# A change to a kernel

A Trainium2 kernel in Tile. Each change is traced through the code before it is run; then its result is given, and at the end why.

## The inputs

From the reference program:

~~~python
D_MODEL = 2048
BATCH = 1
SEQ = 512
DEPTH = 2
DEC_BATCH = 1
DEC_SEQ = 64
PAST_LEN = 128
CHUNK = 64
N_EVEN = (DEPTH + 1) // 2
N_ODD = DEPTH // 2
A_HEADS = 8
A_HEAD_DIM = 128
A_WIDTH = A_HEADS * A_HEAD_DIM
IDX_HEADS = 16
IDX_DIM = 64
IDX_W_SCALE = (IDX_HEADS * IDX_DIM) ** -0.5
TOPK_MAX = 256
A_QBLOCK = 32
N_BUCKETS = 32
MAX_DISTANCE = 128
B_HEAD_DIM = 64
B_WIDTH = D_MODEL
B_HEADS = B_WIDTH // B_HEAD_DIM
B_GROUPS = 4
B_HPG = B_HEADS // B_GROUPS
B_STATE = 128
CONV_W = 4
B_CONV_DIM = B_WIDTH + 2 * B_GROUPS * B_STATE
DT_MIN = 1e-3
DT_MAX = 1e-1
C_HEADS = 16
Q_LORA = 512
KV_LORA = 512
QK_NOPE = 128
QK_ROPE = 64
V_DIM = 128
C_WIDTH = C_HEADS * V_DIM
ROPE_THETA = 10000.0
MLA_SCALE = (QK_NOPE + QK_ROPE) ** -0.5
C_QBLOCK = 128
ALPHA = (2 * DEPTH) ** 0.25
BETA = (8 * DEPTH) ** -0.25
EPS = 1e-5
SPLIT0 = (A_WIDTH, A_WIDTH, A_WIDTH, A_WIDTH, IDX_HEADS * IDX_DIM, IDX_DIM, IDX_HEADS, B_WIDTH, B_CONV_DIM, B_HEADS)
W_IN0 = sum(SPLIT0)
~~~

The reference program's inputs, by name, type and shape:

~~~text
x_prompt: float32 [1, 512, 2048]
x_sample: float32 [1, 64, 2048]
cache_a_k: float32 [1, 1, 128, 8, 128]
cache_a_v: float32 [1, 1, 128, 8, 128]
cache_a_kidx: float32 [1, 1, 128, 64]
state_b_conv: float32 [1, 1, 3, 3072]
state_b_ssm: float32 [1, 1, 32, 64, 128]
cache_c_latent: float32 [1, 1, 128, 512]
cache_c_krope: float32 [1, 1, 128, 64]
t5_bias: float32 [32, 8]
w_in0: float32 [1, 2048, 10352]
w_out0: float32 [1, 3072, 2048]
conv_w: float32 [1, 4, 3072]
conv_b: float32 [1, 3072]
dt_bias: float32 [1, 32]
a_log: float32 [1, 32]
d_skip: float32 [1, 32]
ssm_norm_w: float32 [1, 2048]
ln0_g: float32 [1, 2048]
ln0_b: float32 [1, 2048]
w_in1: float32 [1, 2048, 3136]
q_norm_w: float32 [1, 512]
kv_norm_w: float32 [1, 512]
w_uq: float32 [1, 512, 3072]
w_ukv: float32 [1, 512, 4096]
w_out1: float32 [1, 2048, 2048]
ln1_g: float32 [1, 2048]
ln1_b: float32 [1, 2048]
~~~

## The kernel

This version passes the check below. Parts that the changes do not touch are left out, as marked.

~~~python
import math
from contextlib import ExitStack
import numpy as np
import concourse.bass as bass
import concourse.tile as tile
from concourse import mybir
from concourse._compat import with_exitstack
import concourse._compat as _compat
def _warn_once_fixed(msg, *args, **kwargs):
    kwargs.pop("level", None)
    pass
_compat.warn_once_per_call_stack = _warn_once_fixed
# ... lines 13 to 22 left out
OP = mybir.AluOpType
AX = mybir.AxisListType
PSUM = bass.MemoryType.PSUM
DRAM = bass.MemoryType.DRAM
T = 576
TP = 512
TS = 64
HALF = 288
# ... lines 31 to 45 left out
GC = G_D + 16
# ... lines 47 to 56 left out
def tile_step(ctx, tc, io, units, n_units):
    nc = tc.nc
    V, A, PL, PE, SP = nc.vector, nc.scalar, nc.gpsimd, nc.tensor, nc.sync
    gp = ctx.enter_context(tc.tile_pool(name="gp", bufs=1))
    wp = ctx.enter_context(tc.tile_pool(name="wp", bufs=4))
    xp = ctx.enter_context(tc.tile_pool(name="xp", bufs=1))
    sm = ctx.enter_context(tc.tile_pool(name="sm", bufs=4))
    pp = ctx.enter_context(tc.tile_pool(name="pp", bufs=2, space=PSUM))
    dp = ctx.enter_context(tc.tile_pool(name="dp", bufs=1, space=DRAM))
    mixs = dp.tile([24, 128, T], F32, name="mixs")
    ys = dp.tile([16, 128, T], F32, name="ys")
    gts = dp.tile([16, 128, T], F32, name="gts")
    gsc = dp.tile([8, 128, 640], F32, name="gsc")
# ... lines 70 to 87 stand in the diff
        lo = wp.tile([128, 1024], F32R, name="wlo", tag="wlo")
        parts = [(raw[:, :n], slice(0, n))] if not isinstance(raw, tuple) else [
            (r[:, :512], slice(512 * q, 512 * q + 512)) for q, r in enumerate(raw)]
        for r, c in parts:
            A.copy(hi[:, c], r)
            eng.tensor_sub(lo[:, c], r, hi[:, c].bitcast(F32))
        wts["hi", u], wts["lo", u] = hi, lo
        wts["raw", u] = None
    def w_extra(u, pool):
        w_load(u)
        raw = wts["raw", u]
        hi, lo = (pool.tile([128, 1024], F32R, name=f"x{i}{u}", tag=f"x{i + 2 * (u % 4)}") for i in range(2))
        A.copy(hi, raw)
        V.tensor_sub(lo, raw, hi.bitcast(F32))
# ... lines 102 to 108 stand in the diff
        raw, hi, lo = (wts[a, u] for a in ("raw", "hi", "lo"))
        if load:
            SP.dma_start(raw[:, c], dram_ap(io["wall"], units[u][0] + 256 * q, [[1024, 128], [1, 256]]))
        else:
            A.copy(hi[:, c], raw[:, c])
            V.tensor_sub(lo[:, c], raw[:, c], hi[:, c].bitcast(F32))
    def w_get(u):
        w_split(u)
        w_split(u + 1)
        return wts["hi", u], wts["lo", u]
    def w_ahead(u):
        w_split(u + 2)
        w_load(u + 3)
        w_load(u + 4)
    bg = []
    width = [2]
    def spawn(g):
        bg.append(g)
        return g
    def tick(n=1):
        for _ in range(n):
            for g in list(bg[:width[0]]):
                try:
                    next(g)
                except StopIteration:
                    bg.remove(g)
    def drain():
        while bg:
            tick()
    ucur = [0]
    def take():
        ucur[0] += 1
        return ucur[0] - 1
    def mm3(out, hi, lo, xh, xl, start, stop):
        for a, b, s in ((hi, xh, 0), (hi, xl, 1), (lo, xh, 2)):
            for hf in range(2):
                PE.matmul(out(hf), a, b(hf), start=start and s == 0, stop=stop and s == 2)
    def psd():
        return pp.tile([128, 2, 512], F32, name="pd", tag="d")
    def pss():
        return pp.tile([128, 512], F32, name="ps", tag="s")
    def pst():
        return pp.tile([128, 512], F32, name="pt", tag="t")
    def dense_block(mv, nk, post, m=128, mid=None):
        ps = psd()
        for u8 in range(nk // 8):
            u = take()
            hi, lo = w_get(u)
            if mid is not None and u8 == 1:
                mid()
            for q in range(2):
                for kk in range(4 * q, 4 * q + 4):
                    k = u8 * 8 + kk
                    xh, xl = mv(k)
                    mm3(lambda hf: ps[:m, hf, :HALF], hi[:, kk * 128:kk * 128 + m], lo[:, kk * 128:kk * 128 + m],
                        lambda hf: xh[:, hf * HALF:(hf + 1) * HALF], lambda hf: xl[:, hf * HALF:(hf + 1) * HALF],
                        k == 0, k == nk - 1)
                if q == 0:
                    w_ahead(u)
                else:
                    wts["hi", u] = wts["lo", u] = None
                if not (q == 1 and u8 == nk // 8 - 1):
                    tick()
        post(ps)
        tick()
    def dense_pair(mv, nk, posts, pre=None, every=2):
        pss_ = [psd(), psd()]
        for u8 in range(nk // 8):
            us = [take(), take()]
            ww = []
            for u in us:
                w_split(u)
                ww.append((wts["hi", u], wts["lo", u]))
            w_load(us[1] + 1)
            for kk in range(8):
# ... lines 184 to 186 left out
                xh, xl = mv(k)
                for ps, (hi, lo) in zip(pss_, ww):
                    mm3(lambda hf: ps[:, hf, :HALF], hi[:, kk * 128:kk * 128 + 128], lo[:, kk * 128:kk * 128 + 128],
                        lambda hf: xh[:, hf * HALF:(hf + 1) * HALF], lambda hf: xl[:, hf * HALF:(hf + 1) * HALF],
                        k == 0, k == nk - 1)
                if kk == 0:
                    w_split(us[1] + 1)
                    w_load(us[1] + 2)
                if (kk + 1) % every == 0 and k < nk - 1:
                    tick()
            for u in us:
                wts["hi", u] = wts["lo", u] = None
        for ps, post in zip(pss_, posts):
            post(ps)
            tick()
    def ev(ps):
        return ps[:, :, :HALF]
    def two(ap):
        return ap.rearrange("p (h n) -> p h n", h=2)
    cg = gp.tile([128, GC], F32, name="cg")
    ident = cg[:, G_ID:G_ID + 128]
    onecol = cg[:, G_ONE:G_ONE + 1]
    def stat_rows(srcs, count, ln, c0, n, outs, early=False, fill=()):
        tiles = [(c, min(128, c0 + n - c)) for c in range(c0, c0 + n, 128)]
        w = len(tiles)
        p = pst()
        for j, s in enumerate(srcs):
            for i, (c, m) in enumerate(tiles):
# ... lines 215 to 217 left out
        fill = list(fill)
        st = sm.tile([128, 6, 8], F32, name="st", tag="st", bufs=2)
        ns = len(srcs)
        V.tensor_scalar(st[:, 0:ns, 0:w], p[:, 0:16].rearrange("p (a b) -> p a b", b=8)[:, :ns, 0:w],
                        1.0 / count, None, op0=OP.mult)
        x, r, t = st[:, 5, 0:w], st[:, 3, 0:w], st[:, 4, 0:w]
        mean, nm = st[:, 0, 0:w], st[:, 2, 0:w]
        def spread(v, o):
            p1 = pss()
            p2 = pst() if n > 512 else None
            for i, (c, m) in enumerate(tiles):
                d = p1[:, c - c0:c - c0 + m] if i < 4 else p2[:, :m]
                PE.matmul(d, v[:, i:i + 1].to_broadcast([128, 128]), ident[:, 128 - m:], start=True, stop=True)
            k = min(n, 512)
            A.copy(o[:, c0:c0 + k], p1[:, :k])
            if n > 512:
                V.tensor_copy(o[:, c0 + 512:c0 + n], p2[:, :n - 512])
        if ln:
            V.tensor_scalar(nm, mean, -1.0, None, op0=OP.mult)
            V.tensor_mul(t, mean, mean)
            V.scalar_tensor_tensor(x, st[:, 1, 0:w], EPS, t, op0=OP.add, op1=OP.subtract)
        else:
            V.tensor_scalar(x, mean, EPS, None, op0=OP.add)
        V.tensor_scalar(t.bitcast(I32), x.bitcast(I32), 1, None, op0=OP.logical_shift_right)
        V.tensor_scalar(r.bitcast(I32), t.bitcast(I32), -1, 0x5f3759df, op0=OP.mult, op1=OP.add)
        for _ in range(3):
            V.scalar_tensor_tensor(t, r, -0.5, r, op0=OP.mult, op1=OP.mult)
# ... lines 245 to 249 left out
            V.scalar_tensor_tensor(r, t, 1.5, r, op0=OP.add, op1=OP.mult)
# ... lines 251 to 253 left out
        yield lambda d: [PE.matmul(d[:, c - c0:c - c0 + m], nm[:, i:i + 1].to_broadcast([128, 128]),
                                   ident[:, 128 - m:], start=False, stop=i == w - 1) for i, (c, m) in enumerate(tiles)]
# ... lines 256 to 262 left out
    def softmax_parts(big, npt, qk, vn, vs, out):
        S, PT = {}, {}
        for step in range(7):
# ... lines 266 to 268 left out
            if 0 <= j < 5:
                s = S.pop(j)
                p = pst()
                pt = big.tile([128, 512], F32, name="pt", tag="pt", bufs=npt)
                if j < 4:
                    for k in range(j + 1):
                        PE.transpose(p[:, k * 128:(k + 1) * 128], s[:, k * 128:(k + 1) * 128], ident)
                    A.copy(pt[:, 0:(j + 1) * 128], p[:, 0:(j + 1) * 128])
                else:
                    for a in range(2):
                        PE.transpose(p[:96, 128 * a:128 * a + 128], s[:, 96 * a:96 * a + 96], ident)
                    A.copy(pt[:96, 0:128].rearrange("p (a n) -> p a n", n=64),
# ... lines 281 to 283 left out
            if j >= 0:
                pt = PT.pop(j)
# ... lines 286 to 294 left out
    def normalise(s, n, rows_, nm, scale=1.0, src=None):
        sums = sm.tile([128, 2], F32, name="sums", tag="sums")
        A.activation(s[:rows_, :n], (s if src is None else src)[:rows_, :n], AF.Exp, bias=nm[:rows_], scale=scale,
                     accum_out=sums[:rows_, 0:1])
        V.reciprocal(sums[:rows_, 1:2], sums[:rows_, 0:1])
        V.tensor_scalar(s[:rows_, :n], s[:rows_, :n], sums[:rows_, 1:2], None, op0=OP.mult)
    fpool = [tc.alloc_tile_pool(name="fp", bufs=20)]
    lp = tc.alloc_tile_pool(name="lp", bufs=1, side="right")
    def f():
        return fpool[0].tile([128, 584], F32, name="f", tag="f")
    def fr():
        return fpool[0].tile([128, 584], F32R, name="fr", tag="f")
    xh = [xp.tile([128, T], F32R, name=f"xh{k}") for k in range(16)]
    xl = [xp.tile([128, T], F32R, name=f"xl{k}") for k in range(16)]
    cl = lp.tile([128, LC], F32, name="cl")
    xraw = {}
    def x_load(k):
        if k < 16:
            xraw[k] = f()
            SP.dma_start(xraw[k][:, :T], io["xT"][k])
    def x_split(k):
        r = xraw.pop(k)
        A.copy(xh[k], r[:, :T])
        V.tensor_sub(xl[k], r[:, :T], xh[k].bitcast(F32))
# ... lines 319 to 354 left out
        for src, n in ((ikp, 512), (iks, 192)):
# ... lines 356 to 362 left out
    def small_proj(b):
# ... lines 364 to 382 left out
        A.activation(z, z, AF.Exp, scale=-1.0)
        V.tensor_scalar(w, z, 2.0, None, op0=OP.add)
# ... lines 385 to 390 left out
        V.scalar_tensor_tensor(q, q, 1.0, z, op0=OP.add, op1=OP.mult)
        V.tensor_scalar(w, dtx, 0.0, None, op0=OP.max)
        V.scalar_tensor_tensor(dtn, q, 2.0, w, op0=OP.mult, op1=OP.add)
# ... lines 394 to 410 left out
        for a, m in enumerate((cen, tri)):
            p, p2 = pss(), pst()
# ... lines 413 to 464 left out
    def t5_prep():
# ... lines 466 to 476 left out
        for h in range(8):
            p, p2 = pss(), pst()
# ... lines 479 to 489 left out
    mvx = lambda k: (xh[k], xl[k])
    iqs = {}
    def post_iq(j):
        def post(ps):
            if j == 0:
                for i in (1, 2, 3):
                    W[i] = f()
            X_ = []
            for par in range(2):
                x = lp.tile([128, T], F32R, name="iqx", tag="RG"[par], bufs=2)
                a, b = (slice(0, 64), slice(64, 128))[::1 if par == 0 else -1]
                pv = ps[a, :, :HALF]
                A.copy(two(x[a]), pv)
                V.tensor_sub(two(x[b]), pv, two(x[a].bitcast(F32)))
                X_.append(x)
            spawn(idx_pair(j, X_))
            if j == 7:
                spawn(topk())
# ... lines 508 to 517 left out
    dense_pair(mvx, 16, [post_b0, post_iq(0)], pre=pre_x)
# ... lines 519 to 525 left out
    def post_conv(cb, key):
        def post(ps):
            raw = f()
            PL.memset(raw[:, 0:3], 0.0)
            PL.tensor_scalar(raw[:, 515:518], cl[:, L_ST + 3 * cb:L_ST + 3 * cb + 3], 1.0, None, op0=OP.mult)
            A.copy(raw[:, 3:291], ps[:, 0, 0:288])
            A.copy(raw[:, 291:515], ps[:, 1, 0:224])
            A.copy(raw[:, 518:582], ps[:, 1, 224:288])
            PL.tensor_scalar(bco[:, cb, 0, :], raw[:, 512:515], 1.0, None, op0=OP.mult)
            PL.tensor_scalar(bco[:, cb, 1, :], raw[:, 579:582], 1.0, None, op0=OP.mult)
            acc = f()
            a = acc[:, :579]
            w = lambda j: cw[:, 4 * cb + j:4 * cb + j + 1]
            V.tensor_scalar(a, raw[:, 0:579], w(0), cbias[:, cb:cb + 1], op0=OP.mult, op1=OP.add)
            for j in range(1, 4):
                V.scalar_tensor_tensor(a, raw[:, j:j + 579], w(j), a, op0=OP.mult, op1=OP.add)
            A.activation(raw[:, :579], a, AF.Tanh)
            V.scalar_tensor_tensor(raw[:, :579], raw[:, :579], 1.0, a, op0=OP.add, op1=OP.mult)
            X[key] = raw
# ... lines 545 to 548 left out
    def silu_from(ps, dst=None):
        zh, th = f(), f()
        A.activation(two(zh[:, :T]), ev(ps), AF.Copy, scale=0.5)
        A.activation(th[:, :T], zh[:, :T], AF.Tanh)
        V.scalar_tensor_tensor(zh[:, :T], th[:, :T], 1.0, zh[:, :T], op0=OP.add, op1=OP.mult)
        return zh
    def post_z(key):
        def post(ps):
            X[key] = silu_from(ps)
# ... lines 558 to 560 left out
    def ssd(g):
# ... lines 562 to 567 left out
        p, p2 = pss(), pst()
# ... lines 569 to 578 left out
        p, p2 = pss(), pst()
# ... lines 580 to 634 left out
        for j in range(4):
# ... lines 636 to 678 left out
            t1 = lp.tile([128, 448], F32, name="tmp", tag="tmp", bufs=2)
# ... lines 680 to 696 left out
        rb = f()
# ... lines 698 to 719 left out
    def post_a(kind, h):
        def post(ps):
            if kind == "g":
                ATT["g", h] = silu_from(ps)
                return
            t = f()
            A.copy(two(t[:, :T]), ev(ps))
            ATT[kind, h] = t
            if kind == "k":
                SP.dma_start(fo["ak"][h], t[:, :T])
            if kind == "v":
                SP.dma_start(fo["av"][h], t[:, :T])
        return post
    def attn_a(h, ap_):
# ... lines 734 to 748 left out
        p, p2 = pss(), pst()
# ... lines 750 to 752 left out
        def hl(n, tag, bufs=1):
            return [ap_.tile([128, n], F32R, name=tag, tag=tag + x, bufs=bufs) for x in "hl"]
# ... lines 755 to 785 left out
        for step in range(6):
# ... lines 787 to 789 left out
            if j >= 0:
                s = S.pop(j)
                p = pst()
                if j < 4:
# ... lines 794 to 797 left out
                    src = p[:, 0:128 * (j + 1)].rearrange("p (k n) -> p k n", n=128)
# ... lines 799 to 827 left out
    for kind, h in order[:-1]:
        dense_block(mvx, 16, post_a(kind, h))
        if kind == "v":
            if ap_ is None:
                drain()
                lp.release()
                ap_ = tc.alloc_tile_pool(name="apool", bufs=1, side="right", reuse_waits="tile")
            spawn(attn_a(h, ap_))
    ar = []
    arp = []
# ... lines 838 to 842 left out
    def pre_m(k):
        if k == 16:
            drain()
            for i in W:
                W[i] = None
            ap_.release()
            arp.append(tc.alloc_tile_pool(name="arp", bufs=1, side="right", reuse_waits="tile"))
            ar.extend(arp[0].tile([128, T if a < 8 else 704], F32R, name=f"ar{a}") for a in range(16))
# ... lines 851 to 853 left out
    def m_conv(k):
        m_load(k)
        r = mraw.pop(k)
        h, l = mvm(k)
        A.copy(h[:, :T], r[:, :T])
        V.tensor_sub(l[:, :T], r[:, :T], h[:, :T].bitcast(F32))
    def mvm(k):
        return (xh[k], xl[k]) if k < 16 else (ar[k - 16][:, :T], ar[k - 8][:, :T])
    Y, XR = {}, {}
    S12 = []
    def res_load(o, src, tile_=None):
        if o < 16 and o not in XR:
            XR[o] = f() if tile_ is None else tile_
            SP.dma_start(XR[o][:, :T], src[o])
            if src is ys:
                c = G_LN + 16 + o
                A.activation(XR[o][:, :T], XR[o][:, :T], AF.Identity, bias=cg[:, c:c + 1])
    def post_out(o, src):
        def post(ps, c=slice(0, T), eng=PL):
            if o not in Y:
                res_load(o, src)
                Y[o] = f()
            x, y = XR[o], Y[o]
            n = c.stop - c.start
            v = two if n == T else (lambda ap: ap)
            V.scalar_tensor_tensor(v(y[:, c]), v(x[:, c]), ALPHA, ev(ps) if n == T else ps, op0=OP.mult, op1=OP.add)
            if not S12:
                S12.extend([f(), f()])
                A.copy(S12[0][:, :T], y[:, :T])
                A.activation(S12[1][:, :T], y[:, :T], AF.Square)
            else:
                A.activation(x[:, c], y[:, c], AF.Square)
                eng.tensor_add(S12[0][:, c], S12[0][:, c], y[:, c])
                eng.tensor_add(S12[1][:, c], S12[1][:, c], x[:, c])
            if c.stop == T:
                XR[o] = None
            if 1 < o + 1 < 16:
                res_load(o + 1, src)
        return post
    LNR = []
    o_src = [io["xT"]]
    dense_block(mvx, 16, post_a("g", 7), mid=lambda: [m_conv(k) for k in range(4)])
    dense_pair(mvm, 24, [post_out(0, io["xT"]), post_out(1, io["xT"])], pre=pre_m, every=1)
    for o in range(2, 15):
        dense_block(mvm, 24, post_out(o, io["xT"]))
    ou = [take() for _ in range(3)]
    qu = [take() for _ in range(8)]
    for u in ou + qu[:1]:
        w_split(u)
    w_load(qu[1])
    w_load(qu[2])
    arp.append(tc.alloc_tile_pool(name="lnp", bufs=1, side="right", reuse_waits="tile"))
    LNR.extend(arp[1].tile([128, T], F32, name=f"lnr{j}") for j in range(2))
    cq = []
    with tc.manual_schedule():
        hc = [slice(0, HALF), slice(HALF, T)]
        po = [psd(), psd()]
        o15 = post_out(15, io["xT"])
        def out_half(hf, k0, k1):
            for k in range(k0, k1):
                w = slice(128 * (k % 8), 128 * (k % 8) + 128)
                hi, lo = wts["hi", ou[k // 8]], wts["lo", ou[k // 8]]
                mh, ml = mvm(k)
                for i, (m, x) in enumerate(((hi, mh), (hi, ml), (lo, mh))):
                    PE.matmul(po[hf][:, 0, :HALF], m[:, w], x[:, hc[hf]], start=(k == 0 and i == 0),
                              stop=(k == 23 and i == 2))
        def ext(e, eng):
            u = qu[4 + e]
            w_load(u)
            raw = wts["raw", u]
            for q in range(2):
                h, l, c = ar[4 * e + q][:, :512], ar[4 * e + 2 + q][:, :512], slice(512 * q, 512 * q + 512)
                A.copy(h, raw[:, c])
                eng.tensor_sub(l, raw[:, c], h.bitcast(F32))
            wts["raw", u] = None
            if e < 2:
                w_load(u + 2)
        def sub(o, hf):
            y = Y[o][:, hc[hf]]
            PL.tensor_add(y, y, LNR[1][:, hc[hf]])
        def scale(o, hf):
            y, c = Y[o][:, hc[hf]], G_LN + o
            V.scalar_tensor_tensor(y, y, cg[:, c:c + 1], LNR[0][:, hc[hf]], op0=OP.mult, op1=OP.mult)
            A.activation(xh[o][:, hc[hf]], y, AF.Identity, bias=cg[:, c + 16:c + 17])
        def rest(o, hf):
            c = G_LN + 16 + o
            V.scalar_tensor_tensor(xl[o][:, hc[hf]], Y[o][:, hc[hf]], cg[:, c:c + 1], xh[o][:, hc[hf]].bitcast(F32),
                                   op0=OP.add, op1=OP.subtract)
            if hf == 1:
                SP.dma_start(ys[o], Y[o][:, :T])
        def tiles_(o0, o1, hf, between={}):
            for o in range(o0, o1):
                scale(o, hf)
# ... lines 947 to 951 left out
        def release(us):
            for u in us:
                wts["hi", u] = wts["lo", u] = None
        LAG = 2
        pq = [psd(), psd()]
        def quad(s0, s1):
            for s in range(s0, s1):
                hf, i = divmod(s, 16 + LAG)
                for p in range(2):
# ... lines 961 to 963 left out
                    for b in (2 * p, 2 * p + 1):
                        out = pq[p][:, b % 2, :HALF]
                        if k < 8:
                            w = slice(128 * k, 128 * k + 128)
                            hi, lo = wts["hi", qu[b]][:, w], wts["lo", qu[b]][:, w]
                        else:
                            q, w = (k - 8) // 4, slice(128 * (k % 4), 128 * (k % 4) + 128)
                            hi, lo = ar[4 * b + q][:, w], ar[4 * b + 2 + q][:, w]
                        for j, (m, x) in enumerate(((hi, xh[k]), (hi, xl[k]), (lo, xh[k]))):
                            PE.matmul(out, m, x[:, hc[hf]], start=(k == 0 and j == 0), stop=(k == 15 and j == 2))
                    if k == 15:
                        for b in (2 * p, 2 * p + 1):
                            if hf == 0:
                                cq.append(f())
                            A.copy(cq[b][:, hc[hf]], pq[p][:, b % 2, :HALF])
        out_half(0, 0, 24)
        o15(po[0][:, 0, :HALF], hc[0], V)
        st = stat_rows(S12, 2048, True, 0, HALF, LNR, early=True)
# ... lines 982 to 985 left out
        w_split(qu[1])
        w_load(qu[3])
# ... lines 988 to 995 left out
        w_split(qu[2])
        w_load(qu[4])
# ... lines 998 to 1000 left out
        w_split(qu[3], PL)
        w_load(qu[5])
        sub(7, 0)
        o15(po[1][:, 0, :HALF], hc[1], PL)
        release(ou)
        fill = [lambda: scale(8, 0), lambda: scale(9, 0), lambda: rest(8, 0), lambda: scale(10, 0),
                lambda: rest(9, 0), lambda: scale(11, 0), lambda: rest(10, 0), lambda: rest(11, 0)]
        st = stat_rows(S12, 2048, True, HALF, HALF, LNR, early=True, fill=fill)
# ... lines 1009 to 1011 left out
        ext(0, PL)
# ... lines 1013 to 1027 left out
        w_load(nu)
        w_load(nu + 1)
        quad(9, 11)
        next(st)
        for o in range(16):
            sub(o, 1)
        quad(11, 12)
        tiles_(12, 16, 0)
        quad(12, 15)
        tiles_(0, 4, 1)
        quad(15, 20)
        for a in range(4, 16, 2):
            tiles_(a, a + 2, 1)
            quad(16 + a, 18 + a)
        release(qu[:4])
        w_split(nu)
# ... lines 1044 to 1061 stand in the diff
        s = f()
        A.activation(s[:, :T], ts_[0][:, :T], AF.Square)
        for j in range(1, 4):
            q = f()
            A.activation(q[:, :T], ts_[j][:, :T], AF.Square)
            PL.tensor_add(s[:, :T], s[:, :T], q[:, :T])
        yield
        yield
        rb = f()
        rg = stat_rows([s], 512, False, 0, T, [rb])
        next(rg)
        yield
        next(rg)
        yield
# ... lines 1076 to 1094 stand in the diff
            A.dma_start(dst[b:b + 32, :T], src[b + 32:b + 64, :T])
            A.dma_start(dst[b + 32:b + 64, :T], src[b:b + 32, :T])
    ropet = []
    def rope_load():
        for a in range(2):
            ropet.append(f())
            SP.dma_start(ropet[a][:, :T], io["rope"][:, a])
    def rope(t, sw, n):
        PL.tensor_mul(sw[:n, :T], sw[:n, :T], ropet[1][:n, :T])
        V.tensor_mul(t[:n, :T], t[:n, :T], ropet[0][:n, :T])
        V.tensor_add(t[:n, :T], t[:n, :T], sw[:n, :T])
    def post_kr(ps):
        t, sw = f(), f()
        A.copy(two(t[:64, :T]), ev(ps)[:64])
        swap_halves(sw, t, 64)
        spawn(finish_kr(t, sw))
    def finish_kr(t, sw):
        yield
        rope(t, sw, 64)
# ... lines 1114 to 1133 stand in the diff
    def half_unit(ps, hi, lo, base, mh, ml, n):
        for k in range(4):
            w = slice(base + 128 * k, base + 128 * k + 128)
            mm3(lambda hf: ps[:, hf, :n], hi[:, w], lo[:, w],
                lambda hf: mh[k][:, hf * n:(hf + 1) * n], lambda hf: ml[k][:, hf * n:(hf + 1) * n], k == 0, k == 3)
            if k == 1:
                tick()
    for p_ in range(8):
        if p_ % 2 == 0:
            u = take()
            hi, lo = w_get(u)
        ps = psd()
        half_unit(ps, hi, lo, 512 * (p_ % 2), cqh, cql, HALF)
# ... lines 1147 to 1149 left out
        A.copy(two(t[:, :T]), ev(ps))
# ... lines 1151 to 1154 left out
        tick()
    finish_qr(7, *turn)
    drain()
    ropet.clear()
    fpool[0].release()
    cp = tc.alloc_tile_pool(name="cp", bufs=2, reuse_waits="tile")
# ... lines 1161 to 1164 left out
    for d0, n, src in ((0, 512, krs[:, 0:512]), (512, 128, io["krp"]), (640, 64, krs[:, 512:576])):
        r = cp.tile([128, 512], F32, name="s", tag="s", bufs=2)
        SP.dma_start(r[0:64, :n], src)
        SP.dma_start(r[64:128, :n], src)
        A.copy(krh[:, d0:d0 + n], r[:, :n])
        V.tensor_sub(krl[:, d0:d0 + n], r[:, :n], krh[:, d0:d0 + n].bitcast(F32))
    def attn_c(h, knh, knl, qr, vn):
        par = h % 2
        vc = slice(128 * par, 128 * par + 128)
        g = cp.tile([128, T], F32, name="gate", tag="gate", bufs=1)
        SP.dma_start(g, gts[h])
        def qk(i):
# ... lines 1177 to 1179 left out
            qs, ks = slice(q0, q0 + r), slice(k0, k0 + n)
            PE.matmul(p[:r, :n], xh[h][:, qs], knh[:, ks], start=True, stop=False)
            PE.matmul(p[:r, :n], xh[h][:, qs], knl[:, ks], start=False, stop=False)
            PE.matmul(p[:r, :n], xl[h][:, qs], knh[:, ks], start=False, stop=False)
            PE.matmul(p[:r, :n], qr[:, qs], krh[:, ks], start=False, stop=False)
            PE.matmul(p[:r, :n], qr[:, qs], krl[:, ks], start=False, stop=True)
            if i < 4:
                V.memset(p[0:64, 128 * i + 64:128 * i + 128], NEG)
            nm = sm.tile([128, 2], F32, name="nmc", tag="nmc")
            V.tensor_reduce(nm[:r, 0:1], p[:r, :n], axis=AX.X, op=OP.max)
            V.tensor_scalar(nm[:r, 1:2], nm[:r, 0:1], -C_SCALE, None, op0=OP.mult)
            s = cp.tile([128, 512], F32, name="s", tag="s", bufs=2)
            normalise(s, n, r, nm[:, 1:2], scale=C_SCALE, src=p)
# ... lines 1193 to 1199 stand in the diff
                done[h] = 1
        for _ in softmax_parts(cp, 2, qk, lambda kt: vn[:, kt, vc],
                               lambda a: vn[:96, 4 + a, vc], out):
            yield
    def need(h):
        while h >= 0 and h not in done:
            tick()
    width[0] = 1
    for pr_ in range(8):
        u = take()
        hi, lo = w_get(u)
        for par in range(2):
            h = 2 * pr_ + par
            ps = psd()
            half_unit(ps, hi, lo, 512 * par, cqh, cql, HALF)
            A.copy(two(xh[h]), ev(ps))
            V.tensor_sub(two(xl[h]), ev(ps), two(xh[h].bitcast(F32)))
            if par == 0:
                w_ahead(u)
            tick()
# ... lines 1220 to 1222 left out
        for par in range(2):
            x = cp.tile([128, T], F32R, name="qrx", tag="qrx", bufs=4)
            a, b = (slice(0, 64), slice(64, 128))[::1 if par == 0 else -1]
            A.copy(x[a], t[a])
            V.tensor_sub(x[b], t[a], x[a].bitcast(F32))
            qrx.append(x)
        u = take()
        hi, lo = w_get(u)
        kns = []
        for par in range(2):
            ps = psd()
            half_unit(ps, hi, lo, 512 * par, lah, lal, 352)
# ... lines 1235 to 1237 left out
            A.copy(two(kh), ps[:, :, :352])
            V.tensor_sub(two(kl), ps[:, :, :352], two(kh.bitcast(F32)))
            kns.append((kh, kl))
            if par == 0:
                w_ahead(u)
            tick()
        u = take()
        hi, lo = w_get(u)
        need(2 * pr_ - 3)
        vn = cp.tile([128, 6, 256], F32, name="vn", tag="vn", bufs=2)
        for tt in range(3):
            ps = psd()
            for hf in range(2):
                c0, m = tok[2 * tt + hf]
                for k in range(4):
                    w = slice(256 * k, 256 * k + 256)
                    for s, (a, b) in enumerate(((lah, hi), (lal, hi), (lah, lo))):
# ... lines 1255 to 1258 left out
                if hf == 0:
                    tick()
            m = tok[2 * tt][1]
            A.copy(vn[:m, 2 * tt:2 * tt + 2], ps[:m, :, :256])
            tick()
        for par in range(2):
            spawn(attn_c(2 * pr_ + par, *kns[par], qrx[par], vn))
    def pre_o(k):
        need(k)
        if k == 15:
            drain()
            cp.release()
# ... lines 1271 to 1277 stand in the diff
    dense_pair(mvx, 16, [post_out(0, ys), post_out(1, ys)], pre=pre_o, every=1)
    for o in range(2, 12):
        dense_block(mvx, 16, post_out(o, ys))
        if o >= 8:
            w_extra(n_units - 12 + o, tp)
    us = []
    for b in range(4):
        us.append([take(), take()])
        for u in us[b]:
            w_split(u)
        res_load(12 + b, ys)
    LNR.extend(tp.tile([128, T], F32, name=f"lnr{j}") for j in range(2))
    with tc.manual_schedule():
        pb = [psd(), psd()]
        cut = 320
        hc = [slice(0, cut), slice(cut, T)]
        hn = [cut, T - cut]
        bank = [[pb[b % 2][:, b // 2, :n] for b in range(4)] for n in hn]
        posts = [post_out(12 + b, ys) for b in range(4)]
        def half(b, hf, k0=0, k1=16):
            c = hc[hf]
            for k in range(k0, k1):
                w = slice(128 * (k % 8), 128 * (k % 8) + 128)
                hi, lo = wts["hi", us[b][k // 8]], wts["lo", us[b][k // 8]]
                for i, (m, x) in enumerate(((hi, xh[k]), (hi, xl[k]), (lo, xh[k]))):
                    PE.matmul(bank[hf][b], m[:, w], x[:, c], start=(k == 0 and i == 0), stop=(k == 15 and i == 2))
        def sums(b, hf, eng):
            posts[b](bank[hf][b], hc[hf], eng)
        def fin(o, hf, eng):
# ... lines 1307 to 1309 left out
            if eng is A:
                A.activation(d, y, AF.Identity, scale=cg[:, j:j + 1], bias=cg[:, j + 16:j + 17])
            else:
                eng.tensor_scalar(d, y, cg[:, j:j + 1], cg[:, j + 16:j + 17], op0=OP.mult, op1=OP.add)
            if hf == 0:
                SP.dma_start(fo["y"][o, :, hc[0]], y)
            elif o == p:
                src = Y[p][:, cut - n:T].rearrange("p (a n) -> p a n", n=n)
                SP.dma_start(fo["y"][o - 1:o + 1, :, hc[1]].rearrange("a p n -> p a n"), src)
        def norm0(o):
            y = Y[o][:, hc[0]]
            eng = PL if o % 3 == 2 else V
# ... lines 1322 to 1353 left out
        def on_bank(i):
            PE.matmul(bank[1][i], ident, Y[on_pe[i]][:, c], start=True, stop=False)
            minus(bank[1][i])
# ... lines 1357 to 1360 left out
        for o in on_pl:
            PL.tensor_add(Y[o][:, c], Y[o][:, c], LNR[1][:, c])
        for o in range(16):
# ... lines 1364 to 1366 left out
            V.tensor_mul(y, bank[1][on_pe.index(o)] if o in on_pe else y, LNR[0][:, c])
            fin(o, 1, PL if o in (9, 12, 14) else A)
    fpool[0].release()
    tp.release()
# ... lines 1371 to 1373 left out
def _blk(w, cols):
    b = w[:, cols]
    if b.shape[1] < 128:
        b = np.concatenate([b, np.zeros((b.shape[0], 128 - b.shape[1]), b.dtype)], axis=1)
    return b.reshape(-1, 128, 128)
def _units_of(b):
    return [b[8 * i:8 * i + 8].transpose(1, 0, 2).reshape(128, 1024) for i in range(b.shape[0] // 8)]
def _pack_weights(w_in0, w_out0, w_in1, w_uq, w_ukv, w_out1):
    c = _COLS0
    r = lambda a, n=128: list(range(a, a + n))
    units = []
    def pair(b1, b2):
        for a, b in zip(_units_of(b1), _units_of(b2)):
            units.extend((a, b))
    b0 = _blk(w_in0, r(c["ik"], 64) + r(c["dt"], 32) + r(c["iw"], 16))
    pair(b0, _blk(w_in0, r(c["iq"])))
    for j in range(1, 8):
        units.extend(_units_of(_blk(w_in0, r(c["iq"] + 128 * j))))
    for g in range(4):
        xs = [c["x"] + 2048 + 128 * g, c["x"] + 2560 + 128 * g]
        xs += [c["x"] + 512 * g + 128 * j for j in range(4)] + [c["z"] + 512 * g + 128 * j for j in range(4)]
        for o in xs:
            units.extend(_units_of(_blk(w_in0, r(o))))
    order = []
    for h in range(7):
        order += [("q", h), ("k", h), ("v", h), ("g", h)]
    order = order[:-1] + [("q", 7), ("k", 7), ("v", 7), ("g", 6), ("g", 7)]
    for kind, h in order:
        units.extend(_units_of(_blk(w_in0, r(c[kind] + 128 * h))))
    wo = np.concatenate([w_out0[1024:], w_out0[:1024]], axis=0)
# ... lines 1404 to 1416 stand in the diff
        units.append(np.concatenate(qr[p:p + 2], axis=1))
    for p in range(8):
        hs = (2 * p, 2 * p + 1)
        units.append(np.concatenate([half(w_uq, r(192 * h)) for h in hs], axis=1))
        units.append(np.concatenate([half(w_ukv, r(256 * h)) for h in hs], axis=1))
        units.append(half(w_ukv, sum((r(256 * h + 128) for h in hs), [])))
    pair(_blk(w_out1, r(0)), _blk(w_out1, r(128)))
    for o in range(2, 16):
        units.extend(_units_of(_blk(w_out1, r(128 * o))))
    table, off = [], 0
    for u in units:
        table.append((off, u.shape[1]))
        off += u.size
    return np.concatenate([u.reshape(-1) for u in units]), table
# ... lines 1431 to 1434 left out
def _layout(i):
# ... lines 1436 to 1439 left out
    wall, table = _pack_weights(i["w_in0"][0], i["w_out0"][0], i["w_in1"][0], i["w_uq"][0], i["w_ukv"][0],
# ... lines 1441 to 1447 left out
    a["cg"] = np.concatenate([ident, vis, np.ones((128, 128), f32), col(i["ln0_g"][0]), col(i["ln0_b"][0]),
# ... lines 1449 to 1465 left out
    a["latp"] = i["cache_c_latent"][0, 0].T.reshape(4, 128, 128)
# ... lines 1467 to 1482 left out
    vp, vs = both(r["av"], (8, 128))
    ip, is_ = both(r["kidx"], (64,))
    bc = c(r["bconv"].transpose(2, 3, 1, 0)).reshape(2, 3, 3072)
    sm = c(r["ssm"].transpose(0, 2, 1)).reshape(2, 32, 64, 128)
    lp, ls = both(r["lat"], (512,))
    rp, rs = both(r["krope"], (64,))
    n = lambda a: a[None, None]
    return (yp[None], ys[None], n(kp), n(ks), n(vp), n(vs), n(ip), n(is_), n(bc[0]), n(bc[1]), n(sm[0]), n(sm[1]),
            n(lp), n(ls), n(rp), n(rs))
def kernel(**inputs):
    import concourse.bacc as _bacc
    import concourse.tile as _tile
# ... lines 1495 to 1501 stand in the diff
    with _tile.TileContext(nc, schedule_with_timeline_sim=True) as tc:
        tile_step(tc, io, table, len(table))
    r = _run(nc, [{f"in_{k}": v for k, v in arrays.items()}], core_ids=[0])
    return _unlayout({k: np.asarray(r.results[0][f"out_{k}"]) for k in _OUTS})
~~~

## The check

Each version is built for the chip and then run in the instruction-level simulator with its race detector on. The run must end, and the outputs must be finite and agree with the reference within bounds. A version can fail by a data race, a semaphore race, a deadlock, NaN or inf, wrong values, a read of memory that it has not written, or a refusal by the build. The simulator fills memory that was never written with NaN and refuses most reads of bytes that still belong to an earlier tile. Tile gives a tile its slot at its first write; tiles of one tag take their slots in the order in which the code first writes them, while other ready work may be reordered; a deadlock over slots is found when the kernel is built.

## Change 1, to the kernel above

~~~diff
--- before.py
+++ after.py
@@ -70,18 +70,30 @@
     rows = dp.tile([2, 32, T], F32, name="rows")
     krs = dp.tile([64, T], F32, name="krs")
     qrs = dp.tile([8, 128, T], F32, name="qrs")
+    lats = dp.tile([4, 128, T], F32, name="lats")
     wts = {}
     def w_load(u):
         if u >= n_units or ("raw", u) in wts:
             return
         off, n = units[u]
-        raw = wp.tile([128, 1024], F32, name="wraw", tag="wraw", bufs=2)
+        raw = wraw()
         SP.dma_start(raw[:, :n], dram_ap(io["wall"], off, [[n, 128], [1, n]]))
         wts["raw", u] = raw
+    def wraw():
+        return wp.tile([128, 1024], F32, name="wraw", tag="wraw", bufs=5)
+    whole = set()
+    def w_pieces(raw):
+        hi = wp.tile([128, 1024], F32R, name="whi", tag="whi")
+        lo = wp.tile([128, 1024], F32R, name="wlo", tag="wlo")
+        A.copy(hi, raw)
+        V.tensor_sub(lo, raw, hi.bitcast(F32))
+        return hi, lo
     def w_split(u, eng=V):
         if u >= n_units or ("hi", u) in wts:
             return
         w_load(u)
+        if u in whole:
+            return
         n = units[u][1]
         raw = wts["raw", u]
         hi = wp.tile([128, 1024], F32R, name="whi", tag="whi")
@@ -102,7 +114,7 @@
         wts["hi", u], wts["lo", u], wts["raw", u] = hi, lo, None
     def w_part(u, q, load):
         if ("raw", u) not in wts:
-            wts["raw", u] = wp.tile([128, 1024], F32, name="wraw", tag="wraw", bufs=2)
+            wts["raw", u] = wraw()
             wts["hi", u] = wp.tile([128, 1024], F32R, name="whi", tag="whi")
             wts["lo", u] = wp.tile([128, 1024], F32R, name="wlo", tag="wlo")
         c = slice(256 * q, 256 * q + 256)
@@ -1044,18 +1056,20 @@
         w_split(nu + 1)
         w_load(nu + 2)
         quad(32, 36)
-    CQ = {("q", j): cq[j] for j in range(4)}
+    CQ = {("kv", j): cq[j] for j in range(4)}
     S12.clear()
     Y.clear()
     LNR.clear()
-    arp.pop().release()
-    def post_c(kind, j):
+    while arp:
+        arp.pop().release()
+    ra = tc.alloc_tile_pool(name="ra", bufs=1, side="right", reuse_waits="tile")
+    cqh, cql = ([ra.tile([128, T], F32R, name=f"cq{x}{j}") for j in range(4)] for x in "hl")
+    def post_q(j):
         def post(ps):
-            t = f()
-            A.copy(two(t[:, :T]), ev(ps))
-            CQ[kind, j] = t
+            A.copy(two(cqh[j].bitcast(F32)), ev(ps))
+            CQ["q", j] = cqh[j].bitcast(F32)
             if j == 3:
-                spawn(c_norm(kind))
+                spawn(c_norm("q"))
         return post
     def c_norm(kind):
         ts_ = [CQ.pop((kind, j)) for j in range(4)]
@@ -1076,19 +1090,15 @@
         for j in range(4):
             t = ts_[j]
             c = (G_QN if kind == "q" else G_KVN) + j
-            V.scalar_tensor_tensor(t[:, :T], t[:, :T], cg[:, c:c + 1], rb[:, :T], op0=OP.mult, op1=OP.mult)
             if kind == "q":
-                h, l = ar[j], ar[4 + j]
-                A.copy(h[:, :T], t[:, :T])
-                V.tensor_sub(l[:, :T], t[:, :T], h[:, :T].bitcast(F32))
+                n_ = cql[j].bitcast(F32)
+                V.scalar_tensor_tensor(n_, t, cg[:, c:c + 1], rb[:, :T], op0=OP.mult, op1=OP.mult)
+                A.copy(cqh[j], n_)
+                V.tensor_sub(cql[j], n_, cqh[j].bitcast(F32))
             else:
+                V.scalar_tensor_tensor(t[:, :T], t[:, :T], cg[:, c:c + 1], rb[:, :T], op0=OP.mult, op1=OP.mult)
                 SP.dma_start(fo["lat"][j], t[:, :T])
-                h, l = ar[8 + j], ar[12 + j]
-                p = f()
-                SP.dma_start(p[:, 0:128], io["latp"][j])
-                for d0, d1, src in ((0, 512, t[:, 0:512]), (640, 704, t[:, 512:576]), (512, 640, p[:, 0:128])):
-                    A.copy(h[:, d0:d1], src)
-                    V.tensor_sub(l[:, d0:d1], src, h[:, d0:d1].bitcast(F32))
+                SP.dma_start(lats[j], t[:, :T])
             yield
     def swap_halves(dst, src, n):
         for b in range(0, n, 64):
@@ -1114,20 +1124,155 @@
         SP.dma_start(fo["krope"], t[:64, :T])
         SP.dma_start(krs, t[:64, :T])
         yield
-    def post_gate(j):
-        def post(ps):
-            g = silu_from(ps)
-            SP.dma_start(gts[j], g[:, :T])
-        return post
-    spawn(c_norm("q"))
-    for j in range(4):
-        if j == 3:
-            rope_load()
-        dense_block(mvx, 16, post_c("kv", j))
+    L_, R_ = slice(0, HALF), slice(HALF, T)
+    TT = {}
+    T1 = []
+    def sums_x(gt):
+        for k in range(8):
+            a, b = f(), f()
+            PL.tensor_add(a[:, :T], xh[k].bitcast(F32), xl[k].bitcast(F32))
+            PL.tensor_add(b[:, :T], xh[k + 8].bitcast(F32), xl[k + 8].bitcast(F32))
+            yield
+            if k % 2 == 0:
+                T1.append(f())
+            t1 = T1[k // 2][:, HALF * (k % 2):HALF * (k % 2) + HALF]
+            V.tensor_sub(t1, a[:, L_], a[:, R_])
+            V.tensor_sub(a[:, R_], a[:, R_], b[:, R_])
+            V.scalar_tensor_tensor(b[:, R_], t1, -1.0, b[:, R_], op0=OP.mult, op1=OP.subtract)
+            V.tensor_add(b[:, L_], b[:, L_], b[:, R_])
+            for n_, src in ((3, a[:, R_]), (2, b[:, R_]), (4, b[:, L_])):
+                h, l = (gt.tile([128, HALF], F32R, name=f"T{n_}{x}{k}") for x in "hl")
+                A.copy(h, src)
+                V.tensor_sub(l, src, h.bitcast(F32))
+                TT[n_, k] = h, l
+            yield
+    def place_t1(k):
+        t1 = T1[k // 2][:, HALF * (k % 2):HALF * (k % 2) + HALF]
+        A.copy(xh[k][:, R_], t1)
+        V.tensor_sub(xl[k][:, R_], t1, xh[k][:, R_].bitcast(F32))
+    X7 = [lambda k: (xh[k][:, L_], xl[k][:, L_]), lambda k: TT[3, k], lambda k: TT[2, k],
+          lambda k: (xh[k + 8][:, L_], xl[k + 8][:, L_]), lambda k: (xh[k][:, R_], xl[k][:, R_]),
+          lambda k: TT[4, k], lambda k: (xh[k + 8][:, R_], xl[k + 8][:, R_])]
+    def gates(n):
+        u0 = ucur[0]
+        W7, S1 = {}, {}
+        raw = lambda i, j: wts["raw", u0 + 4 * i + j]
+        def free(i, j):
+            wts["raw", u0 + 4 * i + j] = None
+        def weights(m):
+            i, s = divmod(m, 7)
+            if i >= n:
+                w_split(u0 + 4 * n + s)
+                return
+            a21, a11, a22, a12 = (raw(i, j) for j in range(4))
+            if s == 0:
+                S1[i] = wraw()
+                W7[m] = w_pieces(a11)
+                PL.tensor_add(S1[i], a21, a22)
+                PL.tensor_add(a21, a21, a11)
+            elif s == 1:
+                W7[m] = w_pieces(a21)
+                free(i, 0)
+            elif s == 2:
+                V.tensor_add(a11, S1[i], a11)
+                W7[m] = w_pieces(a11)
+            elif s == 3:
+                W7[m] = w_pieces(a12)
+                V.tensor_add(a12, a12, a11)
+                free(i, 1)
+            elif s == 4:
+                W7[m] = w_pieces(S1.pop(i))
+            elif s == 5:
+                W7[m] = w_pieces(a22)
+                free(i, 2)
+            else:
+                W7[m] = w_pieces(a12)
+                free(i, 3)
+        late = []
+        for m in range(7 * n):
+            i, s = divmod(m, 7)
+            for at, j in ((0, 0), (2, 1), (4, 2), (5, 3)):
+                if s == at:
+                    w_load(u0 + 4 * (i + 1) + j)
+            if m == 0:
+                weights(0)
+                weights(1)
+            weights(m + 2)
+            if s == 0:
+                p1, p2 = psd(), psd()
+                a, b, c, d = (p[:, h, :HALF] for p in (p1, p2) for h in range(2))
+                z0, z1 = f(), f()
+            if i == 0 and s < 2:
+                for k in range(4):
+                    place_t1(4 * s + k)
+                if s == 1:
+                    T1.clear()
+            if s == 3:
+                for o, z in late:
+                    SP.dma_start(gts[o], z[:, :T])
+                late.clear()
+            hi, lo = W7.pop(m)
+            bank = (a, d, a, b, c, d, c)[s]
+            for k in range(8):
+                w = slice(128 * k, 128 * k + 128)
+                h, l = X7[s](k)
+                for j, (m_, x) in enumerate(((hi[:, w], h), (hi[:, w], l), (lo[:, w], h))):
+                    PE.matmul(bank, m_, x, start=s in (0, 1, 3, 4) and k + j == 0, stop=k == 7 and j == 2,
+                              skip_group_check=True)
+            if s == 0:
+                A.copy(z0[:, L_], a)
+            elif s == 2:
+                A.copy(z0[:, R_], a)
+                V.tensor_sub(z1[:, R_], d, z0[:, R_])
+            elif s == 3:
+                V.tensor_add(z0[:, L_], z0[:, L_], b)
+            elif s == 4:
+                V.tensor_sub(z1[:, R_], z1[:, R_], c)
+            elif s == 5:
+                V.tensor_sub(z1[:, L_], d, z0[:, R_])
+            elif s == 6:
+                V.tensor_add(z0[:, R_], z0[:, R_], c)
+            if s in (5, 6):
+                o, z = ((2 * i + 1, z1), (2 * i, z0))[s - 5]
+                th = f()
+                A.activation(th[:, :T], z[:, :T], AF.Tanh, scale=0.5)
+                V.scalar_tensor_tensor(z[:, :T], th[:, :T], 1.0, z[:, :T], op0=OP.add, op1=OP.mult)
+                late.append((o, z))
+            tick()
+        for o, z in late:
+            SP.dma_start(gts[o], z[:, :T])
+        ucur[0] += 4 * n
+    spawn(c_norm("kv"))
+    rope_load()
     dense_block(mvx, 16, post_kr, m=64)
-    for j in range(16):
-        dense_block(mvx, 16, post_gate(j))
-    cqh, cql, lah, lal = ar[0:4], ar[4:8], ar[8:12], ar[12:16]
+    dense_block(mvx, 16, post_q(0))
+    drain()
+    ropet.clear()
+    fpool[0].release()
+    fpool[0] = tc.alloc_tile_pool(name="fs", bufs=10, reuse_waits="tile")
+    gt = tc.alloc_tile_pool(name="gt", bufs=1, side="right", reuse_waits="tile")
+    spawn(sums_x(gt))
+    whole.update(range(ucur[0] + 6, ucur[0] + 6 + 32))
+    for j in range(1, 4):
+        dense_block(mvx, 16, post_q(j))
+    while len(TT) < 24:
+        tick()
+    gates(8)
+    gt.release()
+    rope_load()
+    rl = tc.alloc_tile_pool(name="rl", bufs=1, side="right", reuse_waits="tile")
+    lah, lal = ([rl.tile([128, 704], F32R, name=f"la{x}{j}") for j in range(4)] for x in "hl")
+    def lat_split():
+        for j in range(4):
+            t, p = f(), f()
+            SP.dma_start(t[:, :T], lats[j])
+            SP.dma_start(p[:, 0:128], io["latp"][j])
+            yield
+            h, l = lah[j], lal[j]
+            for d0, d1, src in ((0, 512, t[:, 0:512]), (640, 704, t[:, 512:576]), (512, 640, p[:, 0:128])):
+                A.copy(h[:, d0:d1], src)
+                V.tensor_sub(l[:, d0:d1], src, h[:, d0:d1].bitcast(F32))
+    spawn(lat_split())
     def finish_qr(p_, t, sw):
         rope(t, sw, 128)
         SP.dma_start(qrs[p_], t[:, :T])
@@ -1193,7 +1338,7 @@
             return s
         def out(j, o):
             c = slice(128 * j, 128 * j + 128) if j < 4 else slice(512, 576)
-            V.tensor_mul(g[:, c], o, g[:, c])
+            V.scalar_tensor_tensor(g[:, c], o, 0.5, g[:, c], op0=OP.mult, op1=OP.mult)
             if j == 4:
                 A.copy(xh[h], g)
                 V.tensor_sub(xl[h], g, xh[h].bitcast(F32))
@@ -1271,7 +1416,8 @@
             fpool[0] = tc.alloc_tile_pool(name="fq", bufs=22, reuse_waits="tile")
     XR.clear()
     o_src[0] = ys
-    arp[0].release()
+    rl.release()
+    ra.release()
     tp = tc.alloc_tile_pool(name="tp", bufs=1, side="right", reuse_waits="tile")
     for o in range(2):
         res_load(o, ys, tp.tile([128, 1024], F32, name=f"xr{o}", tag=f"x{o}"))
@@ -1404,13 +1550,14 @@
     pair(_blk(wo, r(0)), _blk(wo, r(128)))
     for o in range(2, 16):
         units.extend(_units_of(_blk(wo, r(128 * o))))
-    four = [_units_of(_blk(w_in1, r(128 * o))) for o in range(4)]
+    four = [_units_of(_blk(w_in1, r(128 * o))) for o in range(4, 8)]
     units.extend(four[o][a] for a in range(2) for o in range(4))
-    for o in range(4, 8):
+    units.extend(_units_of(_blk(w_in1, r(1024, 64))))
+    for o in range(4):
         units.extend(_units_of(_blk(w_in1, r(128 * o))))
-    units.extend(_units_of(_blk(w_in1, r(1024, 64))))
-    for o in range(16):
-        units.extend(_units_of(_blk(w_in1, r(1088 + 128 * o))))
+    for o in range(0, 16, 2):
+        (a11, a12), (a21, a22) = (_units_of(_blk(w_in1, r(1088 + 128 * (o + e)))) for e in range(2))
+        units.extend((a21, a11, a22, a12))
     half = lambda w, cols: w[:, cols].reshape(4, 128, -1).transpose(1, 0, 2).reshape(128, -1)
     qr = [half(w_uq, sum((r(192 * h + 128, 64) for h in (2 * p, 2 * p + 1)), [])) for p in range(8)]
     for p in range(0, 8, 2):
@@ -1495,7 +1642,7 @@
     from concourse import mybir as _mybir
     from concourse.bass_utils import run_bass_kernel_spmd as _run
     arrays, table = _layout({k: np.asarray(v) for k, v in inputs.items()})
-    nc = _bacc.Bacc("TRN2", target_bir_lowering=False, num_devices=1)
+    nc = _bacc.Bacc("TRN2", target_bir_lowering=False, num_devices=1, dynamic_dma_scratch_size=1024)
     io = {k: nc.dram_tensor(f"in_{k}", v.shape, _mybir.dt.from_np(v.dtype), kind="ExternalInput").ap()
           for k, v in arrays.items()}
     io["o"] = {k: nc.dram_tensor(f"out_{k}", s, F32, kind="ExternalOutput").ap() for k, s in _OUTS.items()}
~~~

### Trace

**Step 1. The hunks.**
- `lats` is a new DRAM tile. Tag `wraw` goes from 2 to 5 slots through `wraw()`. `whole` marks units that `w_split` only loads. `w_pieces` makes a `whi`/`wlo` pair.
- `w_part` uses the same helper.
- `CQ` now holds "kv" from `cq`. Both `arp` pools are released. Pool `ra` holds `cqh`/`cql`, and `post_q` replaces `post_c`.
- `c_norm` writes `cql`/`cqh` for q, and `fo["lat"]` and `lats` for kv.
- The gate blocks become `sums_x`, `place_t1`, `X7` and `gates(8)`, with pools `fs`, `gt`, `rl` and `lat_split`.
- `out` gains a factor 0.5. `rl` and `ra` are released in place of `arp[0]`.
- The unit order changes in `_pack_weights`. The DMA scratch becomes 1024.

**Step 2. Unit order.** Does the packing match consumption? The first eight units cover columns 128·4 to 128·7, the kv latent, interleaved by K half. `CQ["kv", j]` takes them. Then come the 64-wide `kr` block and q blocks 0 to 3, then groups `(a21, a11, a22, a12)`. The code runs `post_kr`, `post_q(0)`, `post_q(1..3)`, `gates(8)`. The order agrees.

**Step 3. Algebra.** Let A11, A12 be the K halves of output 2i, A21, A22 those of 2i+1, and B the x quarters. `sums_x` gives t1 = B11−B12, T3 = B12−B22, T2 = B12−B11−B22 and T4 = B21+T2. With S1 = A21+A22 and S = S1+A11:
- `z0[R]` after s=2 is A11B11 + S·T2.
- `z1[R]` = (A21+A11)T3 − z0[R] − S1·t1 = A21B12 + A22B22.
- `z1[L]` = d − z0[R] with A22·T4 added, which is A21B11 + A22B21.
- `z0[R]` + c = A11B12 + A12B22, because a12 became A12+S at s=3, after its own split.
- `z0[L]` = A11B11 + A12B21.

All four are the wanted outputs. The signs are consistent.

**Step 4. PSUM accumulation.** `bank = (a, d, a, b, c, d, c)[s]` with start at s in (0, 1, 3, 4). Each of a to d is one 2 KiB bank, and 288 fp32 columns fit. The PSUM page of the Trainium skill says a start clears bits over its own bank only. Bank a is read between s=0 and s=2, then accumulated onto with its bits still set. The hardware allows that read in the middle of a group when synchronised, and the gate matmuls pass `skip_group_check=True`. The results stand.

**Step 5. Gate scale.** The code computes (tanh(z/2)+1)·z, which is 2·z·sigmoid(z). The old form halved z first. `V.scalar_tensor_tensor(g[:, c], o, 0.5, g[:, c], ...)` restores the half.

**Step 6. Overwriting xh right halves.** `place_t1(k)` writes `xh[k][:, R_]` for k = 0..7 at m=0 and m=1. After that, `X7[4]` reads it as t1, while `X7[0]` reads only L. B22 sits in k+8, which is not touched. `while len(TT) < 24: tick()` means `sums_x` has been emitted up to its last TT entries, so its reads precede in code. Closed.

**Step 7. SBUF space while `gt` is live, in bytes.** `wp`: 4·4096·2 + 5·4096 = 53248. `xp`: 32·2304 = 73728. `fs`: 10·2336 = 23360. `ra`: 8·2304 = 18432. `gt`: 48·1152 = 55296. The sum is 224064. The limit is a little under 229376 − 1024 = 228352, which leaves about 4,100 for `gp` and `sm`. `GC` is defined partly in left-out lines, so the total cannot be completed. Nothing printed shows an overflow.

**Step 8. Which raw tiles are live on entry to `gates`?** Let g be the first gate unit. `whole.update(range(ucur[0] + 6, ...))` stands before three two-unit blocks, so it starts at g. The last block takes g−2 and g−1. For u = g−1, `w_get` calls `w_split(g)`, which loads g and returns because g is in `whole`. `w_ahead(g-1)` then does `w_split(g+1)` (load only), `w_load(g+2)` and `w_load(g+3)`. Raw g−1 has been split and dropped. So four `wraw` tiles are live: a21, a11, a22, a12 of group 0. One slot of five is left.

**Step 9. First trip, m=0, i=0, s=0.** The first statement in the body after the `divmod` is the load loop. Entry `(0, 0)` matches, so `w_load(u0 + 4)` runs. It is not in `wts`, so `raw = wraw()` and `SP.dma_start(...)` make it the fifth live tile. Next, `weights(0)` runs `S1[i] = wraw()` and then `PL.tensor_add(S1[i], a21, a22)`, the first write of a sixth tile. Can any of the five be released first?
- a21 is next touched by `PL.tensor_add(a21, a21, a11)`, which overwrites what the S1 add reads and must follow it. Its last access is `w_pieces(a21)` in `weights(1)`, later still.
- a11 is needed in `V.tensor_add(a11, S1[i], a11)`, which reads S1.
- a22 is read by the S1 add itself, and again at s=5.
- a12 is split at s=3, then has a11 (already containing S1) added.
- u0+4 is a21 of group 1. It is read in `weights(7)` at m=5, whose own S1 comes after this one in the tag's order.

Each release waits directly or indirectly on the S1 add, and the S1 add waits for a release.

**Step 10. Could order save it?** Tiles of one tag are first written in code order, so the DMA for u0+4 takes the fifth slot before S1. Reordering other work does not free a slot.

**Step 11. A middle trip, for contrast.** `weights(7)` runs at m=5. By then group 1 has j=0 (m=0), j=1 (m=2), j=2 (m=4) and j=3 (m=5). Group 0's a12 was freed in `weights(6)` at m=4, and S1[0] had its last read in `weights(4)` at m=2. Live: four plus S1[1], exactly five. At m=7 the next load follows `weights(8)` at m=6, which frees a21. The steady state fits. Only the prologue, where the load precedes `weights(0)` and `weights(1)`, needs six. The last trips, m=54 and 55, call `w_split(u0 + 32)` and `w_split(u0 + 33)`, outside `whole`, so they split normally.

**Step 12. Other slots.** `W7` holds m, m+1 and m+2, three of four `whi` slots. In `fs`, `T1` takes 4 and a/b at most a few more. In `gates`, z0, z1, `th` and two late tiles fit in 10. `lat_split` reads `lats`, written by `c_norm("kv")`, which `drain()` has finished emitting.

**Step 13. Weighing.** The algebra, the bank flags and the scale all hold. The `wraw` count at the first gate trip does not: six tiles must coexist in five slots, on every schedule. A space refusal remains possible but is not shown by the printed lines. The forecast is a slot deadlock found while the kernel is built.

Verdict before the run: it deadlocks (chance of passing: 7 in 100).

### Result

The version deadlocked.

~~~text
DeadlockException: Deadlock detected!
Tile wraw_17459 (needed by I-17464, InstTensorTensor from kernel.py::1171) is waiting for a slot of tag 'wraw' (without tag= or offset=, a tile's tag is its name) of pool 'wp' (bufs=5); all of that tag's slots are held by wraw_17107, wraw_17182, wraw_17254, wraw_17325, wraw_17457.
If the tiles on a line above must be live at the same time, raise bufs= for their tag or give some of them another tag.
  line 1649, in kernel: with _tile.TileContext(nc, schedule_with_timeline_sim=True) as tc:
~~~

## Trying a fix

Step 9 found this fault. In the message, `wraw_17459` is S1, `I-17464` its Pool add; `wraw_17457` is the prefetch for `u0 + 4`, and the other four holders are group 0. `weights(0)` and `weights(1)` must precede that load, as in steady state.

~~~diff
--- before.py
+++ after.py
@@ -1192,10 +1192,10 @@
         for m in range(7 * n):
             i, s = divmod(m, 7)
+            if m == 0:
+                weights(0)
+                weights(1)
             for at, j in ((0, 0), (2, 1), (4, 2), (5, 3)):
                 if s == at:
                     w_load(u0 + 4 * (i + 1) + j)
-            if m == 0:
-                weights(0)
-                weights(1)
             weights(m + 2)
             if s == 0:
~~~

S1 now takes the fifth slot, `weights(1)` gives up a21, and the load for `u0 + 4` inherits that slot. Later peaks stay at five, and at m=5 the load of j=3 still precedes `weights(7)`, which looks up all four units. No space is added. `W7` still holds at most three pairs of four. The remaining risk is a second fault that the build stop hid, in the new pools or the values; a pass is likely. Chance of passing: 83 in 100.

The patched version was refused by the build.

~~~text
DOES NOT COMPILE: [INTERNAL_ERROR] [NCC_INLA001] Unhandled exception with message: === BIR verification failed ===
Reason: Instruction output is consumed by FP32r matmult I-19331 but is not rounded to FP32r
Instruction: I-16916
Opcode: TensorCopy
Instruction Source: (TensorCopy: I-16916)Source Kernel "kernel:"File "kernel.py",line 1069
Output index: 0
Argument AP:
Access Pattern: [[576,128],[1,576]]
Offset: 0
Memory Location: {cqh0_16624}@SB<0,210912>(128x2304)#Internal DebugInfo: <cqh0_16624||[128, 576]>
[cut]
~~~

### A second try, on top of the first

The slot deadlock is gone; a second fault that it hid now shows. The message, cut at its end, blames `I-16916`, a copy at line 1069, writing `cqh0_16624` unrounded though FP32r matmul `I-19331` consumes it. That is `A.copy(two(cqh[j].bitcast(F32)), ev(ps))`, new in `post_q`; the later rounded copy does not excuse it. `c_norm` slips likewise through `n_ = cql[j].bitcast(F32)`. The latent and its normalised value need plain F32 tiles, with only rounded results in `cqh` and `cql`. A tile from `f()` in `post_q(0)` would come from the pool that is released right after it, and in `fs` four would join four `T1` tiles, `a`, `b`, `s`, `q` and `rb`: more names than the ten slots. So all four q blocks go before the switch, in the 20-slot pool, and `whole` moves with them: 6 becomes 8.

~~~diff
--- before.py
+++ after.py
@@ -1067,6 +1067,7 @@
     def post_q(j):
         def post(ps):
-            A.copy(two(cqh[j].bitcast(F32)), ev(ps))
-            CQ["q", j] = cqh[j].bitcast(F32)
+            t = f()
+            A.copy(two(t[:, :T]), ev(ps))
+            CQ["q", j] = t
             if j == 3:
                 spawn(c_norm("q"))
@@ -1091,11 +1092,9 @@
             t = ts_[j]
             c = (G_QN if kind == "q" else G_KVN) + j
+            V.scalar_tensor_tensor(t[:, :T], t[:, :T], cg[:, c:c + 1], rb[:, :T], op0=OP.mult, op1=OP.mult)
             if kind == "q":
-                n_ = cql[j].bitcast(F32)
-                V.scalar_tensor_tensor(n_, t, cg[:, c:c + 1], rb[:, :T], op0=OP.mult, op1=OP.mult)
-                A.copy(cqh[j], n_)
-                V.tensor_sub(cql[j], n_, cqh[j].bitcast(F32))
+                A.copy(cqh[j], t[:, :T])
+                V.tensor_sub(cql[j], t[:, :T], cqh[j].bitcast(F32))
             else:
-                V.scalar_tensor_tensor(t[:, :T], t[:, :T], cg[:, c:c + 1], rb[:, :T], op0=OP.mult, op1=OP.mult)
                 SP.dma_start(fo["lat"][j], t[:, :T])
                 SP.dma_start(lats[j], t[:, :T])
@@ -1246,5 +1245,7 @@
     rope_load()
     dense_block(mvx, 16, post_kr, m=64)
-    dense_block(mvx, 16, post_q(0))
+    whole.update(range(ucur[0] + 8, ucur[0] + 8 + 32))
+    for j in range(4):
+        dense_block(mvx, 16, post_q(j))
     drain()
     ropet.clear()
@@ -1253,7 +1254,4 @@
     gt = tc.alloc_tile_pool(name="gt", bufs=1, side="right", reuse_waits="tile")
     spawn(sums_x(gt))
-    whole.update(range(ucur[0] + 6, ucur[0] + 6 + 32))
-    for j in range(1, 4):
-        dense_block(mvx, 16, post_q(j))
     while len(TT) < 24:
         tick()
~~~

Every printed write to `cqh` and `cql` now has an FP32r output, so the refusal should go. No pool grows: the four latent tiles fit among 20 slots beside `cq`, the rope tables and the norm's temporaries, and `drain()` finishes the q norm before that pool is released. `sums_x` now runs after the q blocks, and `fs` holds less. What remains is a value or race fault that the build refusal hid; a pass is likelier than not. Chance of passing: 77 in 100.

The patched version passed the check.

The patched version passed, though it was not run on a chip. It cures both faults but gives up the overlap in code order of `sums_x` with the q blocks. The last run tested all hunks together. The refusal names only the copy in `post_q`, so no run shows apart that the write through `n_` in `c_norm` would have been refused too; that follows from the rule in the message. The first try's "`weights(0)` and `weights(1)` must precede that load" is too strong: `weights(0)` alone would do, because a21's last reads do not need the load.

## Why change 1 failed

The rule that decides the first fault comes from the code and the check's text: one slot per live tile, first writes in code order. Before the change, `w_split` set the raw entry to `None` once the pieces were made, and no raw tile's release hung on another raw tile's first write, so two slots were enough.

The second fault has a rule of its own, taken from the build's message: what a compute instruction writes to a tile that an FP32r matmul reads has to be written rounded to FP32r (memsets apart: the kernel's `PL.memset` calls through `bitcast(F32)` in `t5_prep` pass). A later rounded write to the same tile did not satisfy the verifier. Before the change, `quad` (for q) and `post_c` (for kv) put the raw latent in a plain tile from `f()`, `c_norm` scaled it there, and only the rounded pieces went to the `ar` tiles that the matmuls read.

On a chip. The build stops while the instructions are being ordered, so no program exists and nothing reaches a chip.

The trace in hindsight. Steps 8 and 9 decided the first fault: four live raw tiles, then u0+4, then S1, with the release chain followed for each holder. Step 11 rightly confined it to the first trip. Step 8 is loose about which call loads what: `w_ahead(g-4)` had already loaded g, `w_ahead(g-3)` had loaded g+1, and `w_ahead(g-2)` had loaded g+2, so at u = g−1 only `w_load(g+3)` is a new load. The four live tiles that it counts are still the right ones.

Step 7 rested on the left-out part of `GC` and on unseen `sm` tiles. The pass shows that the patched version fits, and agrees with the algebra of step 3, the banks of step 4 and the scale of step 5.

Step 12 did not count the tiles of `c_norm("q")` in `fs`; in the patched version that norm has been drained before `fs` opens. The trace named no second fault: step 1 listed that `c_norm` writes `cql`/`cqh`, but no step asked in which dtype `post_q` and `c_norm` write them.

To carry over. When a loop prefetches into the same tag from which its body takes a scratch tile, count the tag's live tiles at the first trip separately from the steady state, in the order of first writes, and check that some holder can be released without the blocked write. When a change reuses the tile of an FP32r matmul's operand as scratch through a `bitcast`, check the dtype of every write to that tile, not only of the last one.
